# A change to a kernel

A Trainium2 kernel in raw Bass. Each change is traced through the code before it is run; then its result is given, and at the end why.

## The inputs

From the reference program:

~~~python
D_MODEL = 1024
BATCH = 1
SEQ = 256
DEPTH = 2
DEC_BATCH = 8
DEC_SEQ = 4
PAST_LEN = 2048
PAGE_SIZE = 128
CHUNK = 128
N_GROUPS_A = 8
D_A = 1024
GROUP_A = D_A // N_GROUPS_A
D_B = 1024
CONV_W = 3
D_PLE = 256
N_KEYS = 128
N_EXPERTS = N_KEYS * N_KEYS
PEER_HEADS = 8
D_QUERY = 256
D_HALF = D_QUERY // 2
TOPK = 16
PEER_BLOCK = 256
EPS = 1e-6
D_IN = 2 * D_A + 3 * D_B + 2 * D_MODEL
kernel_name = 'hybrid_gmlp_shortconv_peer_decoder_step'
_drawn_inputs = setup_inputs
def setup_inputs(seed: int = 0) -> dict:
    key = jax.random.key(seed)
    ks = jax.random.split(key, 32)
    f32 = jnp.float32
    nrm = lambda k, s, sc: (jax.random.normal(k, s, f32) * sc).astype(f32)
    gain = lambda k, s: 1.0 + 0.02 * jax.random.normal(k, s, f32)
    return {
        'x_prompt': nrm(ks[0], (BATCH, SEQ, D_MODEL), 1.0),
        'x_sample': nrm(ks[1], (DEC_BATCH, DEC_SEQ, D_MODEL), 1.0),
        'state_conv': nrm(ks[2], (DEPTH, DEC_BATCH, CONV_W - 1, D_B), 1.0),
        'p_prompt': nrm(ks[3], (DEPTH, BATCH, SEQ, D_PLE), 1.0),
        'p_sample': nrm(ks[4], (DEPTH, DEC_BATCH, DEC_SEQ, D_PLE), 1.0),
        'ln1': gain(ks[5], (DEPTH, D_MODEL)),
        'w_in': nrm(ks[6], (DEPTH, D_MODEL, D_IN), D_MODEL ** -0.5),
        'ln_v': gain(ks[7], (DEPTH, D_A)),
        'w_s': nrm(ks[8], (DEPTH, N_GROUPS_A, CHUNK, CHUNK), CHUNK ** -0.5),
        'b_s': gain(ks[9], (DEPTH, N_GROUPS_A, CHUNK)),
        'conv_w': nrm(ks[10], (DEPTH, CONV_W, D_B), CONV_W ** -0.5),
        'w_a': nrm(ks[11], (DEPTH, D_A, D_MODEL), D_A ** -0.5),
        'w_b': nrm(ks[12], (DEPTH, D_B, D_MODEL), D_B ** -0.5),
        'w_o': nrm(ks[13], (DEPTH, D_MODEL, D_MODEL), D_MODEL ** -0.5),
        'ln2': gain(ks[14], (DEPTH, D_MODEL)),
        'w_q': nrm(ks[15], (DEPTH, D_MODEL, PEER_HEADS * D_QUERY), D_MODEL ** -0.5),
        'k1': nrm(ks[16], (DEPTH, N_KEYS, D_HALF), D_HALF ** -0.5),
        'k2': nrm(ks[17], (DEPTH, N_KEYS, D_HALF), D_HALF ** -0.5),
        'u_tab': nrm(ks[18], (DEPTH, N_EXPERTS, D_MODEL), D_MODEL ** -0.5),
        'v_tab': nrm(ks[19], (DEPTH, N_EXPERTS, D_MODEL), PEER_HEADS ** -0.5),
        'ln3': gain(ks[20], (DEPTH, D_MODEL)),
        'w_pg': nrm(ks[21], (DEPTH, D_MODEL, D_MODEL), D_MODEL ** -0.5),
        'w_ple': nrm(ks[22], (DEPTH, D_PLE, D_MODEL), D_PLE ** -0.5),
        'ln_f': gain(ks[23], (D_MODEL,)),
    }
def setup_inputs(seed=0):
    import zlib
    import numpy as np
    out = dict(_drawn_inputs(seed))
    spreads = {}
    factors = {'ln3': 19.532, 'ln_f': 8.435}
    for name, (base, spread) in spreads.items():
        noise = np.random.default_rng([zlib.crc32(name.encode()), seed]).standard_normal(out[name].shape)
        drawn = base * np.exp(spread * noise) if base else spread * noise
        out[name] = __import__('jax').numpy.asarray(drawn.astype(out[name].dtype))
    for name, factor in factors.items():
        out[name] = (out[name] * factor).astype(out[name].dtype)
    return out
~~~

## The kernel

This version passes the check below. Parts that the changes do not touch are left out, as marked.

~~~python
import concourse.bass as bass
from concourse import mybir
from contextlib import ExitStack
P = 128
DEPTH = 2
D = 1024
C = D // P
SEQ, DEC_B, DEC_S = 256, 8, 4
DEC = DEC_B * DEC_S
T = SEQ + DEC
CHUNK = 128
GROUPS = 8
HEADS = 8
KEYS = 128
TOPK = 16
# ... lines 16 to 24 stand in the diff
Q_B = 16
Q_O = 18
Q_Q = 20
Q_U = 24
Q_V = Q_U + KEYS // 4
Q_PLE = Q_V + KEYS // 4
# ... lines 31 to 41 stand in the diff
EVACS = UNITS - KEYS
NORMS = 4
SQUARES = 4 * C
# ... lines 45 to 50 stand in the diff
U32 = mybir.dt.uint32
ALU = mybir.AluOpType
# ... lines 53 to 59 stand in the diff
        def sb(name, shape, dt, where=ctx):
            return where.enter_context(nc.sbuf_tensor(name, shape, dt))
        def sem(name):
            return ctx.enter_context(nc.semaphore(name))
# ... lines 64 to 66 left out
        h_hi = sb("h_hi", [P, C, T], F32R)
        h_lo = sb("h_lo", [P, C, T], F32R)
        gains = sb("gains", [P, DEPTH, 8, C], F32)
        iota = sb("iota", [P, P], F32)
        ident = sb("ident", [P, P], F32)
# ... lines 72 to 81 stand in the diff
        t_op = sb("t_op", [P, C, T], F32, front)
        b_hi = sb("b_hi", [P, C, T], F32R, front)
        b_lo = sb("b_lo", [P, C, T], F32R, front)
        ext = sb("ext", [P, C, EXT], F32, front)
# ... lines 86 to 88 left out
        ws = sb("ws", [P, GROUPS, CHUNK], F32, mixer)
        ws_blk = sb("ws_blk", [DEC, GROUPS, DEC], F32, mixer)
        bias = sb("bias", [1, GROUPS, T], F32, mixer)
        prev = sb("prev", [P, C, DEC_B, 2], F32, mixer)
# ... lines 93 to 110 stand in the diff
        cand = hit[:, 2:4, :, :]
        cand2 = row[:, :, :].rearrange("p (r h) (a b) -> p r (h a) b", r=2, b=TOPK)
# ... lines 113 to 124 stand in the diff
        lo = sem("lo")
        mm = sem("mm")
        mm_half = sem("mm_half")
        hi_half = sem("hi_half")
        lo_half = sem("lo_half")
        evac = sem("evac")
        passed = sem("passed")
# ... lines 132 to 141 left out
        back = sem("back")
# ... lines 143 to 161 left out
        sc_ok = sem("sc_ok")
        sc_in = sem("sc_in")
# ... lines 164 to 170 left out
        g_used = sem("g_used")
        iota_ok = sem("iota_ok")
        au_ok = sem("au_ok")
# ... lines 174 to 179 stand in the diff
        def sample(ap):
            return ap.rearrange("p c (b s) -> p c b s", b=DEC_B)
        def unit_ap(tensor, k):
            return tensor[:, bass.ds(k, 1), :].rearrange("p o n -> p (o n)")
        @block.sync
        def _(sp):
            quads = stream.rearrange("(q j) p n -> j q p n", j=4)
            sp.dma_start(gains[:, :, :, :], gains_in).then_inc(gains_got, 16)
            for c in range(0, C, 2):
                sp.dma_start(x[:, c:c + 2, :], x_in[:, c:c + 2, :]).then_inc(x_got[c // 2], 16)
# ... lines 190 to 196 left out
                    sp.dma_start(raw[:, j, :], src).then_inc(raw_in[j], 16)
            for j in range(2):
                sp.wait_ge(lo, DEPTH * UNITS + (j - 3))
# ... lines 200 to 205 stand in the diff
            pool.affine_select(ident[:, :], ident[:, :], [[-1, P]], ALU.is_equal, 0.0, base=0,
                               channel_multiplier=1).then_inc(const_pool, 1)
            def sum_chunks(n, order=range(C)):
                acc = sq[:, order[0], :]
                for k in range(1, C):
                    pool.wait_ge(sq_ok, n + k + 1)
                    a = pool.tensor_tensor(acc, acc, sq[:, order[k], :], ALU.add)
                    if k < C - 1:
                        pool.drain()
                a.then_inc(sum_ok, 1)
            with pool.Fori(0, DEPTH) as L:
                sum_chunks(L * SQUARES)
                pool.wait_ge(x_up, L * X_UPS + C)
                pool.sem_inc(passed, 1)
                pool.memset(ws_blk[:, :, :], 0.0)
                pool.drain()
                pool.dma_start(ws[:, :, :], ws_in[bass.ds(L, 1)].rearrange("o p g t -> (o p) g t")
                               ).then_inc(mixw_got, 16)
                pool.dma_start(bias[:, :, :], bias_in[bass.ds(L, 1)]).then_inc(mixw_got, 16)
# ... lines 225 to 234 left out
                pool.sem_inc(passed, 1)
# ... lines 236 to 239 left out
                pool.drain().then_inc(mixw_ok, 1)
# ... lines 241 to 263 left out
                pool.drain().then_inc(cx_ok, 1)
                pool.wait_ge(cx_ok, L + 1)
                pool.sem_inc(passed, 1)
                pool.dma_start(conv_out[bass.ds(L, 1)].rearrange("o p c s -> (o p) (c s)"),
                               flat(after[:, :, :])).then_inc(out_c, 16)
                pool.tensor_tensor(z[:, 16:24, :], z[:, 16:24, :], z[:, 24:32, :], ALU.add)
                pool.drain()
                pool.tensor_tensor(z[:, 16:24, :], z[:, 16:24, :], z[:, 0:8, :], ALU.add)
                pool.drain()
                pool.wait_ge(evac, L * EVACS + (4 + 4 * 10))
                pool.sem_inc(passed, 1)
                pool.tensor_tensor(z[:, 32:40, :], z[:, 32:40, :], z[:, 16:24, :], ALU.mult).then_inc(conv_ok, 1)
                pool.wait_ge(t_ok, L * T_OPS + 3 * C)
                pool.sem_inc(passed, 1)
# ... lines 278 to 280 left out
                pool.wait_ge(evac, L * EVACS + (4 + 4 * Q_Q))
                pool.sem_inc(passed, 1)
                pool.dma_start(x_keep, flat(x[:, :, :])).then_inc(kept, 16)
                pool.wait_ge(lo, L * UNITS + 4 * Q_U + 2)
                pool.sem_inc(passed, 1)
                pool.sem_inc(lo_half, 2)
# ... lines 287 to 289 left out
                with pool.Fori(0, U_TOP + U_ONLY) as i:
                    for j in range(4):
                        pool.wait_ge(hi_half, L * N_FINE + i * 4 + (j + 1))
# ... lines 293 to 309 stand in the diff
                pool.wait_ge(t_ok, DEPTH * T_OPS + (half + 1) * (C // 2))
                pool.dma_start(y_out[:, half * (C // 2):(half + 1) * (C // 2), :],
                               t_op[:, half * (C // 2):(half + 1) * (C // 2), :]).then_inc(out_y, 16)
            pool.wait_ge(out_v, 16 * DEPTH)
            pool.wait_ge(out_c, 16 * DEPTH)
            pool.wait_ge(kept, 16 * DEPTH)
            pool.wait_ge(out_y, 32)
        @block.scalar
        def _(act):
            for _ in range(4):
                act.nop().then_inc(evac, 1)
# ... lines 321 to 324 left out
            for c in range(C):
                act.wait_ge(x_got[c // 2], 16)
                act.activation(h_hi[:, c, :], x[:, c, :], ACT.Copy, scale=gains[:, 0, 0, c:c + 1]).then_inc(op_hi, 1)
            for j in range(2):
                act.wait_ge(raw_in[j], 16)
                act.activation(w_hi[:, j, :], raw[:, j, :], ACT.Copy).then_inc(hi, 1)
            for c in range(C):
                squares(c)
            with act.Fori(0, DEPTH) as L:
                q0 = act.snap(L * QUADS)
                u0 = act.snap(L * UNITS)
                def split(q, j):
                    act.wait_ge(raw_in[j], (q0 + q) * 16 + 16)
                    act.activation(w_hi[:, j % 2, :], raw[:, j, :], ACT.Copy).then_inc(hi, 1)
                def segment(q_first, quads, evacuate):
                    with act.Fori(0, quads) as i:
                        for j in range(4):
                            act.wait_ge(mm, u0 + i * 4 + (4 * q_first + j + 1))
                            evacuate(i, j).then_inc(evac, 1)
                            split(i + (q_first + (j + 2) // 4), (j + 2) % 4)
                def fine_segment(first, quads, beside=None):
                    with act.Fori(first, first + quads) as i:
                        for j in range(4):
                            k = (j + 2) % 4
                            act.wait_ge(mm_half, L * N_FINE + i * 4 + (j + 1))
                            act.wait_ge(raw_in[k], (q0 + i) * 16 + (16 * (Q_U + (j + 2) // 4) + 16))
                            act.activation(w_hi[:, k % 2, 0:D // 2], raw[:, k, 0:D // 2], ACT.Copy
                                           ).then_inc(hi_half, 1)
# ... lines 353 to 359 stand in the diff
                def bring_table(func):
                    act.activation(spare[:, :], eps[:, :], func)
                def mean_root(n):
                    bring_table(ACT.Sqrt)
                    act.wait_ge(ss_ok, L * NORMS + n)
                    act.activation(root[:, :], ps[:, 4, 0:T], ACT.Sqrt, bias=eps[:, 0:1],
                                   scale=1.0 / D).then_inc(rt_ok, 1)
                def upper(dst, src, scale=1.0):
                    act.activation(dst, src, ACT.Copy, scale=scale).then_inc(op_hi, 1)
                def gain(kind, c):
                    return gains[:, :, :, :].rearrange("p l k c -> p (l k c)")[:, bass.ds(L * (8 * C) + kind * C + c, 1)]
                def emptied(n):
                    act.wait_ge(evac, L * EVACS + (n + 5))
# ... lines 373 to 376 left out
                def step(q, j):
                    act.wait_ge(mm, u0 + q * 4 + (j + 1))
                    split(q + (j + 2) // 4, (j + 2) % 4)
# ... lines 380 to 393 left out
                act.drain()
# ... lines 395 to 409 left out
                for k in range(3):
                    act.wait_ge(tr_ok, L * 3 + (k + 1))
                    for half in range(2):
                        rows = P if k < 2 else DEC
# ... lines 414 to 424 left out
                act.sem_inc(passed, 1)
# ... lines 426 to 442 left out
                step(Q_Q, 2)
                step(Q_Q, 3)
                with act.Fori(0, 2) as i:
                    for j in range(4):
                        step(i + (Q_Q + 1), j)
                        act.wait_ge(t_ok, L * T_OPS + i * 4 + (3 * C + j + 1))
                        upper(unit_ap(h_hi, i * 4 + j), unit_ap(t_op, i * 4 + j))
# ... lines 450 to 496 stand in the diff
                        mat_upper(KEYS - 1, 3)
                def gained(k):
                    act.wait_ge(x_up, L * X_UPS + (C + k + 1))
                    upper(b_hi[:, LATE_FIRST[k], :], x[:, LATE_FIRST[k], :], gain(3, LATE_FIRST[k]))
# ... lines 501 to 504 left out
                for j in range(4):
# ... lines 506 to 508 left out
                    a.then_inc(evac, 1)
# ... lines 510 to 533 left out
            act.wait_ge(ss_ok, DEPTH * NORMS + 1)
            act.activation(root[:, :], ps[:, 4, 0:T], ACT.Sqrt, bias=eps[:, 0:1], scale=1.0 / D).then_inc(rt_ok, 1)
        @block.vector
        def _(dve):
            dve.memset(ones[:, :], 1.0).then_inc(const_dve, 1)
            dve.memset(ident[:, :], 1.0).then_inc(const_dve, 1)
# ... lines 540 to 543 left out
            dve.sem_inc(x_up, C)
            for c in range(C):
                dve.wait_ge(op_hi, c + 1)
                dve.scalar_tensor_tensor(out=h_lo[:, c, :], in0=x[:, c, :], scalar=gains[:, 0, 0, c:c + 1],
                                         in1=h_hi[:, c, :].bitcast(F32), op0=ALU.mult, op1=ALU.subtract
                                         ).then_inc(op_lo, 1)
            for j in range(2):
                dve.wait_ge(hi, j + 1)
# ... lines 552 to 557 stand in the diff
                    dve.wait_ge(hi, u0 + q * 4 + (j + 1))
                    dve.tensor_tensor(w_lo[:, j % 2, :], raw[:, j, :], w_hi[:, j % 2, :].bitcast(F32),
                                      ALU.subtract).then_inc(lo, 1)
                def ahead(q, j):
                    split(q + (j + 2) // 4, (j + 2) % 4)
                def segment(q_first, quads):
                    dve.sem_inc(passed, 1)
# ... lines 565 to 569 left out
                def evacuated(quads):
                    dve.wait_ge(evac, L * EVACS + (4 + 4 * quads))
                def inverse_root(n):
                    dve.wait_ge(rt_ok, L * NORMS + n)
                    dve.reciprocal(root[:, :], root[:, :])
                    dve.drain()
                def normalised(kind, c, src):
                    dve.scalar_tensor_tensor(out=unit_ap(t_op, c), in0=unit_ap(src, c), scalar=gain(kind, c),
                                             in1=root[:, :], op0=ALU.mult, op1=ALU.mult).then_inc(t_ok, 1)
# ... lines 579 to 587 left out
                def evacuate(q, j, dst, factor):
                    dve.wait_ge(mm, u0 + q * 4 + (j + 1))
                    dve.tensor_tensor(dst, ps[:, j, 0:T], factor, ALU.mult).then_inc(evac, 1)
# ... lines 591 to 633 left out
                with dve.Fori(0, 2) as i:
                    for j in range(4):
# ... lines 636 to 638 left out
                        dve.tensor_tensor(unit_ap(t_op, i * 4 + j), unit_ap(t_op, i * 4 + j),
                                          unit_ap(z, i * 4 + (40 + j)), ALU.add).then_inc(t_ok, 1)
                        lower(i * 4 + (4 * C + j), i * 4 + j, h_hi, h_lo, t_op)
                for c in range(C):
                    dve.wait_ge(mm, u0 + (4 * Q_O + c + 1))
                    dve.tensor_tensor(x[:, c, :], x[:, c, :], ps[:, c % 4, 0:T], ALU.add).then_inc(evac, 1)
# ... lines 645 to 663 left out
                def top16(pairs):
                    for dst, idx, src, spare in pairs:
                        dve.max(dst[:, 0:8], src)
                    dve.drain()
# ... lines 668 to 670 left out
                    dve.drain()
                    for dst, idx, src, spare in pairs:
                        dve.max(dst[:, 8:16], spare)
                    dve.drain()
                    for dst, idx, src, spare in pairs:
# ... lines 676 to 682 stand in the diff
                    dve.tensor_copy(best2[:, :, :], best[:, :, :])
                    dve.tensor_copy(bestf[:, :, :], besti[:, :, :])
                    dve.drain()
                    firsts = best[:, :, :].rearrange("p (r h) k -> p r h k", h=2)
                    seconds = best2[:, :, :].rearrange("p (r h) k -> p r h k", h=2)
                    dve.tensor_tensor(cand[:, :, :, :], firsts[:, :, 0, :].unsqueeze(3).to_broadcast(grid),
                                      seconds[:, :, 1, :].unsqueeze(2).to_broadcast(grid), ALU.add)
                    dve.drain()
                    top16([(route[:, 2, r0 + r, :], pick[:, r, :], flat(cand[:, r, :, :]),
                            flat(cand2[:, r, :, :])) for r in range(2)])
                    ranks = pick2[:, :, :].rearrange("p (r h) k -> p r h k", h=2)
                    dve.tensor_scalar(ranks[:, :, 0, :], pick[:, :, :], 4, None, ALU.logical_shift_right)
                    dve.tensor_scalar(ranks[:, :, 1, :], pick[:, :, :], 15, None, ALU.bitwise_and)
# ... lines 696 to 704 stand in the diff
                                      bestf[:, :, :].unsqueeze(2).to_broadcast(grid), ALU.mult)
# ... lines 706 to 717 stand in the diff
                                  ALU.subtract)
                dve.drain().then_inc(top_ok, 1)
                dve.wait_ge(ex_ok, L + 1)
                dve.tensor_reduce(total[:, :], route[:, 2, :, :], AX.X, ALU.add)
                dve.drain()
                dve.reciprocal(inverse, total[:, :])
                dve.drain()
# ... lines 725 to 733 stand in the diff
                    grid = [P, 2, P]
                    dve.tensor_tensor(hot2[:, k:k + 2, :], iota_ps.unsqueeze(1).to_broadcast(grid),
                                      routeT[:, 1, bass.ds(g * GROUP + k, 2)].unsqueeze(2).to_broadcast(grid),
                                      ALU.is_equal)
                    for t in (k, k + 1):
                        h = dve.tensor_scalar(hot1[:, t, :], iota_ps, routeT[:, 0, bass.ds(g * GROUP + t, 1)],
# ... lines 740 to 746 stand in the diff
                        for half in range(2):
                            dve.wait_ge(g_ok, 2 * (L * N_GROUPS + g) + (half + 1))
                            if not (last and k == PER_QUAD - 1):
                                one_hots(g + 1, half)
                        dve.wait_ge(evac, L * EVACS + i * 4 + (4 * (Q_U + U_TOP + U_ONLY) + 4 + tiles))
                        part = mat[:, :, bass.ds(g * GROUP, GROUP)]
                        dve.tensor_tensor(part, part, ps[:, 4 + k % 2, :].rearrange("p (k e) -> p e k", k=GROUP),
                                          ALU.mult).then_inc(g_used, 1)
                        if k in tile_after:
                            j = tile_after[k]
# ... lines 757 to 763 stand in the diff
                dve.wait_ge(ones_ok, L + 1)
                dve.sem_inc(passed, 1)
                evacuated(Q_U + U_TOP + U_ONLY)
                one_hots(0, 0)
                one_hots(0, 1)
                dve.drain()
                with dve.Fori(0, U_MIX - 1) as i:
                    spread(i)
# ... lines 772 to 790 stand in the diff
                    if j == 0:
                        mat_lower(KEYS - 1, 3)
                dve.wait_ge(mm, u0 + 4 * Q_PLE)
                dve.wait_ge(back, L * 16 + 16)
                dve.sem_inc(passed, 1)
                for k, c in enumerate(LATE_FIRST):
                    if k == 4:
                        ahead(Q_PLE - 1, 3)
                    dve.tensor_tensor(x[:, c, :], x[:, c, :], ps[:, c, 0:T], ALU.add).then_inc(x_up, 1)
# ... lines 800 to 803 left out
                def gate(c):
                    dve.wait_ge(sig, L * C + (c + 1))
                    dve.tensor_tensor(z[:, 8 + c, :], z[:, 8 + c, :], z[:, c, :], ALU.mult).then_inc(plus, 1)
                def add_gated(c):
                    dve.wait_ge(plus, L * C + (c + 1))
                    dve.tensor_tensor(x[:, c, :], x[:, c, :], z[:, 8 + c, :], ALU.add).then_inc(x_up, 1)
# ... lines 810 to 836 left out
        def _(pe):
# ... lines 838 to 842 left out
            with pe.Fori(0, DEPTH) as L:
                u0 = pe.snap(L * UNITS)
                e0 = pe.snap(L * EVACS)
                def product(out, j, col, rhs_hi, rhs_lo, first, last):
                    wh = w_hi[:, j % 2, col:col + P]
                    wl = w_lo[:, j % 2, col:col + P]
                    pe.matmul(out, wh, rhs_hi, start=first, stop=False)
                    pe.matmul(out, wh, rhs_lo, start=False, stop=False)
                    return pe.matmul(out, wl, rhs_hi, start=False, stop=last)
# ... lines 852 to 908 left out
                segment(Q_O + 1, 1)
                first_quad(Q_Q, 5 * C, a_hi=b_hi, a_lo=b_lo, squares=3)
# ... lines 911 to 925 stand in the diff
                def fine_segment(first, quads):
                    pe.sem_inc(passed, 1)
                    with pe.Fori(first, first + quads) as i:
                        for j in range(4):
                            pe.wait_ge(evac, e0 + i * 4 + (4 * Q_U + j + 1))
                            for c in range(C):
                                if c == 0:
                                    pe.wait_ge(lo_half, L * (N_FINE + 2) + i * 4 + (j + 1))
# ... lines 934 to 959 stand in the diff
                            if done in groups_at:
                                pe.wait_ge(g_used, L * N_GROUPS + i * PER_QUAD + (k + 1))
                                for t in range(GROUP):
                                    if t % 2 == 0:
                                        pe.wait_ge(hot_ok, 2 * (L * N_GROUPS + i * PER_QUAD) + (2 * k + t // 2 + 1))
# ... lines 965 to 968 left out
                                k += 1
                def expert_unit(q, j, e, first=False, last=False):
# ... lines 971 to 977 stand in the diff
                with pe.Fori(1, KEYS // 4 - 1) as i:
# ... lines 979 to 984 stand in the diff
                    pe.wait_ge(lo, u0 + (4 * Q_PLE + j + 1))
                    if j < 2:
                        pe.wait_ge(x_up, L * X_UPS + (C + 2 + 2 * j))
                    else:
                        pe.wait_ge(evac, e0 + (4 * (Q_PLE - KEYS // 4) + j + 3))
# ... lines 990 to 998 left out
def kernel(x_prompt, x_sample, state_conv, p_prompt, p_sample, ln1, w_in, ln_v, w_s, b_s, conv_w, w_a, w_b,
# ... lines 1000 to 1003 left out
    def lay(a):
        return np.ascontiguousarray(np.asarray(a))
# ... lines 1006 to 1009 left out
    at = {n: i * 1024 for i, n in enumerate(["u", "v", "b", "c", "x", "ga", "gb"])}
    stream = np.empty((DEPTH * UNITS, P, D), np.float32)
# ... lines 1012 to 1041 left out
    bs = np.asarray(b_s)
    bias = np.concatenate([bs, bs] + [bs[:, :, 0:DEC_S]] * DEC_B, axis=2)
    keys = np.stack([np.asarray(k1).transpose(0, 2, 1), np.asarray(k2).transpose(0, 2, 1)], axis=2)
# ... lines 1045 to 1050 stand in the diff
        "gains_in": gains,
        "ws_in": lay(wsT),
        "ws_blk_in": lay(wsT[:, 0:DEC_S, :, 0:DEC_S]),
# ... lines 1054 to 1062 left out
    got = run_bass_kernel_spmd(nc, [arrays], core_ids=[0]).results[0]
    y = got["y_out"].transpose(2, 1, 0).reshape(T, D)
    after = got["conv_out"]
# ... lines 1066 to 1069 left out
~~~

## The check

Each version is built for the chip and then run in the instruction-level simulator with its race detector on. The run must end, and the outputs must be finite and agree with the reference within bounds. A version can fail by a data race, a semaphore race, a deadlock, NaN or inf, wrong values, a read of memory that it has not written, or a refusal by the build. The simulator fills memory that was never written with NaN and refuses most reads of bytes that still belong to an earlier tile.

## Change 1, to the kernel above

~~~diff
--- before.py
+++ after.py
@@ -16,9 +16,14 @@
 D_PLE = 256
 CP = D_PLE // P
 EPS = 1e-6
-TT = 96
-NT = T // TT
-ROUTES = NT * HEADS
+TILES = SEQ // P
+PER_BLOCK = P // DEC
+S_BLOCKS = HEADS // PER_BLOCK
+BLOCKS = S_BLOCKS + TILES * HEADS
+PAIRS = BLOCKS // 2
+PICKS = S_BLOCKS * TOPK
+RING = 3
+N_EXPERTS = KEYS * KEYS
 EXT = 2 + SEQ + DEC_B * (2 + DEC_S)
 SEGS = ["v", "u", "c", "x", "b", "ga", "gb"]
 Q_A = 14
@@ -31,11 +36,11 @@
 Q_PG = Q_PLE + 1
 QUADS = Q_PG + 2
 UNITS = 4 * QUADS
-U_MIX = 12
+U_MIX = 16
 GROUP = 4
-N_GROUPS = T // GROUP
+N_GROUPS = SEQ // GROUP
 PER_QUAD = N_GROUPS // U_MIX
-U_ONLY = 4
+U_ONLY = 3
 U_TOP = KEYS // 4 - U_ONLY - U_MIX
 N_FINE = 4 * (U_TOP + U_ONLY)
 E_MIX = 4 * (U_TOP + U_ONLY)
@@ -45,6 +50,8 @@
 LATE_FIRST = [4, 5, 6, 7, 0, 1, 2, 3]
 PREPS = 8 * C + CP
 T_OPS = 4 * C
+HALF = KEYS // 8
+X_UNITS = C * T // SEQ
 X_UPS = 2 * C
 F32 = mybir.dt.float32
 F32R = mybir.dt.float32r
@@ -53,7 +60,7 @@
 ACT = mybir.ActivationFunctionType
 AX = mybir.AxisListType
 LOWEST = -3.0e38
-def hybrid_trunk(nc, stream, x_in, pe_in, conv_in, gains_in, ws_in, ws_blk_in, bias_in, keys_in,
+def hybrid_trunk(nc, stream, u_rows, x_in, pe_in, conv_in, gains_in, ws_in, ws_blk_in, bias_in, keys_in,
                  y_out, conv_out, v_out):
     ctx = ExitStack()
     with ctx:
@@ -72,10 +79,11 @@
         ones = sb("ones", [P, P], F32)
         eps = sb("eps", [P, 1], F32)
         spare = sb("spare", [P, 1], F32)
-        routeT = sb("routeT", [P, 3, T], F32)
-        hot1 = sb("hot1", [P, 4, P], F32)
-        hot2 = sb("hot2", [P, 4, P], F32)
-        act_u = sb("act_u", [P, 2, T], F32)
+        routeT = sb("routeT", [P, 3, SEQ], F32)
+        hot = sb("hot", [P, 2, 4, P], F32)
+        pe_op = sb("pe_op", [P, CP, T], F32)
+        fold = sb("fold", [P, DEC], F32)
+        row_base = sb("row_base", [P, 2], F32)
         front = ExitStack()
         x = sb("x", [P, C, T], F32, front)
         z = sb("z", [P, 7 * C, T], F32, front)
@@ -93,18 +101,29 @@
         after = sb("after", [P, C, 2 + 2 * DEC_B], F32, mixer)
         taps = sb("taps", [P, 3, C], F32, mixer)
         mixer.close()
+        front.close()
         routing = ExitStack()
-        scores = sb("scores", [TT, ROUTES, 2, KEYS], F32, routing)
-        row = sb("row", [TT, 4, KEYS], F32, routing)
-        best = sb("best", [TT, 4, TOPK], F32, routing)
-        besti = sb("besti", [TT, 4, TOPK], U32, routing)
-        hit = sb("hit", [TT, 4, TOPK, TOPK], F32, routing)
-        pick = sb("pick", [TT, 2, TOPK], U32, routing)
-        route = sb("route", [TT, 3, ROUTES, TOPK], F32, routing)
-        total = sb("total", [TT, ROUTES], F32, routing)
+        sb("below", [P, 4 * U_TOP, SEQ], F32, routing)
+        scores = sb("scores", [P, BLOCKS, 2, KEYS], F32, routing)
+        row = sb("row", [P, 4, KEYS], F32, routing)
+        best = sb("best", [P, 4, TOPK], F32, routing)
+        besti = sb("besti", [P, 4, TOPK], U32, routing)
+        hit = sb("hit", [P, 4, TOPK, TOPK], F32, routing)
+        pick = sb("pick", [P, 2, TOPK], U32, routing)
+        route = sb("route", [P, 3, BLOCKS, TOPK], F32, routing)
         routing.close()
-        front.close()
-        mat = sb("mat", [P, KEYS, T], F32)
+        mat = sb("mat", [P, KEYS, SEQ], F32)
+        ring2 = sb("ring2", [P, 2, D], F32)
+        acc = sb("acc", [P, D], F32)
+        xs = sb("xs", [P, D], F32)
+        rows = sb("rows", [P, 2, PICKS], U32)
+        expert = sb("expert", [P, PICKS], F32)
+        share = sb("share", [P, PICKS], F32)
+        act_s = sb("act_s", [P, PICKS], F32)
+        total = sb("total", [P, BLOCKS], F32)
+        hot1 = hot[:, 0, :, :]
+        hot2 = hot[:, 1, :, :]
+        ring = [ring2[:, 0, :], ring2[:, 1, :], hot[:, :, :, :].rearrange("p a t k -> p (a t k)")]
         sq = ext[:, :, 0:T]
         keys = z[:, 5 * C, 0:2 * KEYS].rearrange("p (h k) -> p h k", h=2)
         cut = hit[:, 0:2, :, :].rearrange("p r (h a) b -> p (r h) (a b)", h=2)
@@ -113,12 +132,12 @@
         ps = ctx.enter_context(nc.psum_tensor("ps", [P, 8, 512], F32))
         iota_ps = ps[:, 7, 0:P]
         def small(at, n):
-            return ps[0:TT, 6, at:at + n]
+            return ps[:, 6, at:at + n]
         bestf = small(0, 64).rearrange("p (h k) -> p h k", h=4)
         best2 = small(64, 64).rearrange("p (h k) -> p h k", h=4)
         pick2 = small(128, 64).bitcast(U32).rearrange("p (h k) -> p h k", h=4)
         pickf = small(192, 64).rearrange("p (h k) -> p h k", h=4)
-        inverse = small(256, ROUTES)
+        inverse = small(256, BLOCKS)
         x_keep = nc.dram_tensor("x_keep", (P, C * T), F32, kind="Internal").ap()
         raw_in = [sem(f"raw_in{j}") for j in range(4)]
         hi = sem("hi")
@@ -174,6 +193,14 @@
         ones_ok = sem("ones_ok")
         m_hi = sem("m_hi")
         m_lo = sem("m_lo")
+        fold_ok = sem("fold_ok")
+        xs_ok = sem("xs_ok")
+        rows_ok = sem("rows_ok")
+        ring_in = [sem(f"ring_in{r}") for r in range(RING)]
+        ring_used = sem("ring_used")
+        dots_ok = sem("dots_ok")
+        gelu_s = sem("gelu_s")
+        share_ok = sem("share_ok")
         block = ctx.enter_context(nc.Block())
         def flat(ap):
             return ap.rearrange("p a b -> p (a b)")
@@ -200,6 +227,7 @@
                 sp.dma_start(raw[:, j, :], quads[j, 0]).then_inc(raw_in[j], 16)
         @block.gpsimd
         def _(pool):
+            v_rows = stream.rearrange("k p n -> (k p) n")
             pool.iota(iota[:, :], [[1, P]], base=0, channel_multiplier=0,
                       allow_small_or_imprecise_dtypes=True).then_inc(const_pool, 1)
             pool.wait_ge(const_dve, 3)
@@ -293,17 +321,31 @@
                         lower((j + 2) % 4, 0, D // 2).then_inc(lo_half, 1)
                         pool.wait_ge(hi, L * UNITS + i * 4 + (4 * Q_U + j + 3))
                         lower((j + 2) % 4, D // 2, D).then_inc(lo, 1)
+                def gather(k):
+                    table, at = (u_rows, 0) if k < PICKS else (v_rows, 1)
+                    if k >= RING:
+                        pool.wait_ge(ring_used, L * (2 * PICKS) + (k - RING + 1))
+                    pool.indirect_dma_start(ring[k % RING], None, table,
+                                            bass.IndirectOffsetOnAxis(ap=rows[:, at, k % PICKS:k % PICKS + 1], axis=0)
+                                            ).then_inc(ring_in[k % RING], 16)
+                pool.wait_ge(rows_ok, L + 1)
+                pool.sem_inc(passed, 1)
+                for k in range(RING - 1):
+                    gather(k)
                 with pool.Fori(Q_V - U_MIX, Q_V) as q:
                     for j in range(4):
                         pool.wait_ge(hi, L * UNITS + q * 4 + (j + 3))
                         lower((j + 2) % 4, 0, D).then_inc(lo, 1)
                 pool.wait_ge(evac, L * EVACS + (4 + 4 * Q_V))
                 pool.sem_inc(passed, 1)
-                pool.dma_start(act_u[:, :, :], pe_in[bass.ds(L, 1)].rearrange("o p c t -> (o p) c t")
+                pool.dma_start(pe_op[:, :, :], pe_in[bass.ds(L, 1)].rearrange("o p c t -> (o p) c t")
                                ).then_inc(pe_got, 16)
-                pool.wait_ge(m_lo, L * KEYS + C)
+                gather(RING - 1)
+                pool.wait_ge(m_lo, L * KEYS + X_UNITS)
                 pool.sem_inc(passed, 1)
                 pool.dma_start(flat(x[:, :, :]), x_keep).then_inc(back, 16)
+                for k in range(RING, 2 * PICKS):
+                    gather(k)
                 sum_chunks(L * SQUARES + 3 * C, LATE_FIRST)
             sum_chunks(DEPTH * SQUARES)
             for half in range(2):
@@ -353,7 +395,7 @@
                             act.wait_ge(mm, u0 + i * 4 + (4 * Q_U + j + 1))
                             act.activation(w_hi[:, k % 2, D // 2:D], raw[:, k, D // 2:D], ACT.Copy
                                            ).then_inc(hi, 1)
-                            act.activation(unit_ap(mat, i * 4 + j), ps[:, j, 0:T], ACT.Gelu_apprx_tanh
+                            act.activation(unit_ap(mat, i * 4 + j), ps[:, j, 0:SEQ], ACT.Gelu_apprx_tanh
                                            ).then_inc(evac, 1)
                             if beside is not None:
                                 beside(i * 4 + j)
@@ -450,47 +492,55 @@
                 for j in range(4):
                     step(Q_Q + 3, j)
                 act.wait_ge(out_c, L * 16 + 16)
-                for g in range(ROUTES // 2):
-                    act.wait_ge(sc_ok, L * (ROUTES // 2) + (g + 1))
+                act.wait_ge(xs_ok, L + 1)
+                for half in range(2):
+                    act.activation(xs[:, half * 512:half * 512 + 512], ps[:, 4 + half, :], ACT.Copy)
+                for g in range(PAIRS):
+                    act.wait_ge(sc_ok, L * PAIRS + (g + 1))
                     act.activation(scores[:, 2 * g:2 * g + 2, :, :].rearrange("p a b k -> p (a b k)"),
-                                   ps[0:TT, 4 + g % 4, :], ACT.Copy).then_inc(sc_in, 1)
+                                   ps[:, 6 + g % 2, :], ACT.Copy).then_inc(sc_in, 1)
                 act.drain()
                 act.activation(iota_ps, iota[:, :], ACT.Copy).then_inc(iota_ok, 1)
                 act.wait_ge(kept, L * 16 + 16)
                 bring_table(ACT.Gelu_apprx_tanh)
-                fine_segment(0, U_TOP)
+                def one_tiles(e, n):
+                    return act.activation(mat[:, bass.ds(e, n), :].rearrange("p o t -> p (o t)"),
+                                          ones[:, 0:1].to_broadcast([P, n * SEQ]), ACT.Copy)
+                fine_segment(0, 1)
+                fine_segment(1, U_TOP - 1, lambda u: one_tiles(u + (KEYS - 4 * U_TOP), 1))
                 act.wait_ge(top_ok, L + 1)
                 act.activation(route[:, 2, :, :], route[:, 2, :, :], ACT.Exp).then_inc(ex_ok, 1)
                 bring_table(ACT.Gelu_apprx_tanh)
-                def one_tiles(e, n):
-                    return act.activation(mat[:, bass.ds(e, n), :].rearrange("p o t -> p (o t)"),
-                                          ones[:, 0:1].to_broadcast([P, n * T]), ACT.Copy)
-                per_unit = (KEYS - E_MIX) // (4 * U_ONLY)
-                fine_segment(U_TOP, U_ONLY - 1,
-                             lambda u: one_tiles((u - 4 * U_TOP) * per_unit + E_MIX, per_unit))
+                fine_segment(U_TOP, U_ONLY - 1)
                 act.wait_ge(rT_in, L + 1)
                 act.sem_inc(passed, 1)
+                below = (KEYS - 4 * (U_TOP - 1) - E_MIX) // 4
                 fine_segment(U_TOP + U_ONLY - 1, 1,
-                             lambda u: one_tiles((u - 4 * U_TOP) * per_unit + E_MIX, per_unit))
+                             lambda u: one_tiles((u - (E_MIX - 4)) * below + E_MIX, below))
                 act.drain().then_inc(ones_ok, 1)
                 with act.Fori(0, U_MIX) as i:
                     for j in range(4):
                         step(i + (Q_U + U_TOP + U_ONLY), j)
-                        act.activation(ps[:, j, 0:T], ps[:, j, 0:T], ACT.Gelu_apprx_tanh).then_inc(au_ok, 1)
+                        act.activation(ps[:, j, 0:SEQ], ps[:, j, 0:SEQ], ACT.Gelu_apprx_tanh).then_inc(au_ok, 1)
                 def mat_upper(e, j):
-                    act.activation(h_hi[:, j, :], unit_ap(mat, e), ACT.Copy).then_inc(m_hi, 1)
+                    act.activation(h_hi[:, j, 0:SEQ], unit_ap(mat, e), ACT.Copy).then_inc(m_hi, 1)
                 act.wait_ge(g_used, L * N_GROUPS + (N_GROUPS + 2))
                 for j in range(3):
                     mat_upper(j, j)
                 act.wait_ge(evac, L * EVACS + (4 + 4 * Q_V))
                 act.sem_inc(passed, 1)
-                with act.Fori(0, KEYS // 4 - 1) as i:
-                    for j in range(4):
-                        step(i + Q_V, j)
-                        mat_upper(i * 4 + (j + 3), (j + 3) % 4)
+                def expert_quads(first, last):
+                    with act.Fori(first, last) as i:
+                        for j in range(4):
+                            step(i + Q_V, j)
+                            mat_upper(i * 4 + (j + 3), (j + 3) % 4)
+                expert_quads(0, HALF)
+                act.wait_ge(dots_ok, L + 1)
+                act.activation(act_s[:, :], act_s[:, :], ACT.Gelu_apprx_tanh).then_inc(gelu_s, 1)
+                expert_quads(HALF, KEYS // 4 - 1)
                 act.wait_ge(pe_got, L * 16 + 16)
                 for c in range(CP):
-                    upper(h_hi[:, 4 + c, :], act_u[:, c, :])
+                    upper(h_hi[:, 4 + c, :], pe_op[:, c, :])
                 for j in range(4):
                     step(Q_PLE - 1, j)
                     if j == 0:
@@ -552,6 +602,14 @@
                 dve.tensor_tensor(w_lo[:, j, :], raw[:, j, :], w_hi[:, j, :].bitcast(F32),
                                   ALU.subtract).then_inc(lo, 1)
             dve.wait_ge(const_pool, 2)
+            dve.tensor_tensor(fold[:, :], ident[:, 0:DEC], ident[:, DEC:2 * DEC], ALU.add)
+            dve.drain()
+            for b in range(2, PER_BLOCK):
+                dve.tensor_tensor(fold[:, :], fold[:, :], ident[:, b * DEC:b * DEC + DEC], ALU.add)
+                dve.drain()
+            dve.memset(row_base[:, 0:1], 0.0)
+            dve.memset(row_base[:, 1:2], 4.0 * Q_V * P)
+            dve.drain().then_inc(fold_ok, 1)
             with dve.Fori(0, DEPTH) as L:
                 u0 = dve.snap(L * UNITS)
                 def split(q, j):
@@ -676,7 +734,7 @@
                         dve.max_index(idx[:, 8:16], dst[:, 8:16], spare)
                     dve.drain()
                 def choose(pair):
-                    grid = [TT, 2, TOPK, TOPK]
+                    grid = [P, 2, TOPK, TOPK]
                     r0 = 2 * pair
                     top16([(best[:, h, :], besti[:, h, :], scores[:, r0 + h // 2, h % 2, :], cut[:, h, :])
                            for h in range(4)])
@@ -696,9 +754,9 @@
                     dve.drain()
                     dve.tensor_copy(pickf[:, :, :], pick2[:, :, :])
                     dve.drain()
-                    grid = [TT, 4, TOPK, TOPK]
+                    grid = [P, 4, TOPK, TOPK]
                     dve.tensor_tensor(hit[:, :, :, :], pickf[:, :, :].unsqueeze(3).to_broadcast(grid),
-                                      iota[0:TT, 0:TOPK].unsqueeze(1).unsqueeze(1).to_broadcast(grid),
+                                      iota[:, 0:TOPK].unsqueeze(1).unsqueeze(1).to_broadcast(grid),
                                       ALU.is_equal)
                     dve.drain()
                     dve.tensor_tensor(hit[:, :, :, :], hit[:, :, :, :],
@@ -706,12 +764,22 @@
                     dve.drain()
                     for r in range(2):
                         dve.tensor_reduce(route[:, 0:2, r0 + r, :], hit[:, 2 * r:2 * r + 2, :, :], AX.X, ALU.add)
-                dve.wait_ge(sc_in, L * (ROUTES // 2) + ROUTES // 2)
+                dve.wait_ge(sc_in, L * PAIRS + PAIRS)
                 dve.sem_inc(passed, 1)
-                for pair in range(ROUTES // 2):
+                choose(0)
+                dve.drain()
+                dve.scalar_tensor_tensor(out=expert[:, :], in0=flat(route[:, 0, 0:S_BLOCKS, :]), scalar=float(KEYS),
+                                         in1=flat(route[:, 1, 0:S_BLOCKS, :]), op0=ALU.mult, op1=ALU.add)
+                dve.drain()
+                for k in range(2):
+                    dve.tensor_scalar(rows[:, k, :], expert[:, :], row_base[:, k:k + 1], None, ALU.add)
+                dve.drain().then_inc(rows_ok, 1)
+                dve.tensor_scalar(row_base[:, 0:1], row_base[:, 0:1], float(N_EXPERTS), None, ALU.add)
+                dve.tensor_scalar(row_base[:, 1:2], row_base[:, 1:2], float(UNITS * P), None, ALU.add)
+                for pair in range(1, PAIRS):
                     choose(pair)
                 dve.drain()
-                of_all = [TT, ROUTES, TOPK]
+                of_all = [P, BLOCKS, TOPK]
                 dve.tensor_copy(inverse, route[:, 2, :, 0])
                 dve.drain()
                 dve.tensor_tensor(route[:, 2, :, :], route[:, 2, :, :], inverse.unsqueeze(2).to_broadcast(of_all),
@@ -725,9 +793,10 @@
                 dve.tensor_tensor(route[:, 2, :, :], route[:, 2, :, :], inverse.unsqueeze(2).to_broadcast(of_all),
                                   ALU.mult)
                 dve.drain().then_inc(rt_w, 1)
+                dve.tensor_copy(share[:, :], flat(route[:, 2, 0:S_BLOCKS, :]))
                 dve.wait_ge(rT_ok, L + 1)
                 for k in range(3):
-                    dve.tensor_copy(routeT[:, k, :], ps[:, 4 + k, 0:T])
+                    dve.tensor_copy(routeT[:, k, :], ps[:, 4 + k, 0:SEQ])
                 dve.drain().then_inc(rT_in, 1)
                 def one_hots(g, half):
                     k = 2 * half
@@ -740,7 +809,7 @@
                                               routeT[:, 2, bass.ds(g * GROUP + t, 1)], ALU.is_equal, ALU.mult)
                     h.then_inc(hot_ok, 1)
                 def spread(i, last=False):
-                    tile_after = {1: 0, 3: 1, 4: 2, 5: 3}
+                    tile_after = {0: 0, 1: 1, 2: 2, 3: 3}
                     tiles = 0
                     for k in range(PER_QUAD):
                         g = i * PER_QUAD + k
@@ -757,7 +826,7 @@
                             dve.wait_ge(au_ok, L * (4 * U_MIX) + i * 4 + (j + 1))
                             dve.wait_ge(g_used, L * N_GROUPS + g + 3)
                             tile = unit_ap(mat, i * 4 + (E_MIX + j))
-                            dve.tensor_tensor(tile, tile, ps[:, j, 0:T], ALU.mult).then_inc(evac, 1)
+                            dve.tensor_tensor(tile, tile, ps[:, j, 0:SEQ], ALU.mult).then_inc(evac, 1)
                             tiles += 1
                 dve.wait_ge(iota_ok, L + 1)
                 dve.sem_inc(passed, 1)
@@ -772,19 +841,49 @@
                 spread(U_MIX - 1, last=True)
                 def mat_lower(e, j):
                     dve.wait_ge(m_hi, L * KEYS + e + 1)
-                    dve.tensor_tensor(h_lo[:, j, :], unit_ap(mat, e), h_hi[:, j, :].bitcast(F32),
+                    dve.tensor_tensor(h_lo[:, j, 0:SEQ], unit_ap(mat, e), h_hi[:, j, 0:SEQ].bitcast(F32),
                                       ALU.subtract).then_inc(m_lo, 1)
                 for j in range(3):
                     mat_lower(j, j)
                 dve.wait_ge(lo, u0 + 4 * Q_V + 2)
                 dve.sem_inc(passed, 1)
-                with dve.Fori(0, KEYS // 4 - 1) as i:
+                def landed(k):
+                    before = (2 * PICKS - k % RING + RING - 1) // RING
+                    dve.wait_ge(ring_in[k % RING], L * (16 * before) + 16 * (k // RING + 1))
+                def dot(k):
+                    landed(k)
+                    dve.tensor_tensor_reduce(out=ring[k % RING], in0=ring[k % RING], in1=xs[:, :], scale=1.0,
+                                             scalar=0.0, op0=ALU.mult, op1=ALU.add, accum_out=act_s[:, k:k + 1]
+                                             ).then_inc(ring_used, 1)
+                def weighted(k):
+                    landed(k)
+                    w = act_s[:, k - PICKS:k - PICKS + 1]
+                    if k == PICKS:
+                        dve.tensor_scalar(acc[:, :], ring[k % RING], w, None, ALU.mult).then_inc(ring_used, 1)
+                    else:
+                        dve.wait_ge(ring_used, L * (2 * PICKS) + k)
+                        dve.scalar_tensor_tensor(out=acc[:, :], in0=ring[k % RING], scalar=w, in1=acc[:, :],
+                                                 op0=ALU.mult, op1=ALU.add).then_inc(ring_used, 1)
+                k = 0
+                for i in range(KEYS // 4 - 1):
                     for j in range(4):
                         ahead(i + Q_V, j)
                         mat_lower(i * 4 + (j + 3), (j + 3) % 4)
+                        if j % 2 and 0 < i and k < 2 * PICKS:
+                            if k < PICKS:
+                                dot(k)
+                            else:
+                                weighted(k)
+                            k += 1
+                            if k == PICKS:
+                                dve.drain().then_inc(dots_ok, 1)
+                    if k == PICKS:
+                        dve.wait_ge(gelu_s, L + 1)
+                        dve.tensor_tensor(act_s[:, :], act_s[:, :], share[:, :], ALU.mult)
+                        dve.drain()
                 for c in range(CP):
                     dve.wait_ge(op_hi, L * PREPS + (7 * C + c + 1))
-                    dve.tensor_tensor(h_lo[:, 4 + c, :], act_u[:, c, :], h_hi[:, 4 + c, :].bitcast(F32),
+                    dve.tensor_tensor(h_lo[:, 4 + c, :], pe_op[:, c, :], h_hi[:, 4 + c, :].bitcast(F32),
                                       ALU.subtract).then_inc(op_lo, 1)
                 for j in range(3):
                     ahead(Q_PLE - 1, j)
@@ -911,15 +1010,26 @@
                 segment(Q_Q + 1, 3, b_hi, b_lo)
                 pe.wait_ge(keys_got, L * 16 + 16)
                 pe.wait_ge(evac, e0 + (4 + 4 * (Q_Q + 4)))
-                for r in range(ROUTES):
-                    g, tile, head = r // 2, r // HEADS, r % HEADS
-                    if r % 2 == 0 and g >= 4:
-                        pe.wait_ge(sc_in, L * (ROUTES // 2) + (g - 3))
+                for c in range(C):
+                    m = pe.transpose(ps[:, 4 + c // 4, c % 4 * P:c % 4 * P + P],
+                                     t_op[:, c, SEQ:T].unsqueeze(1).to_broadcast([P, PER_BLOCK, DEC]), ident[:, :])
+                m.then_inc(xs_ok, 1)
+                for r in range(BLOCKS):
+                    g = r // 2
+                    if r % 2 == 0 and g >= 2:
+                        pe.wait_ge(sc_in, L * PAIRS + (g - 1))
                     for half in range(2):
                         at = r % 2 * 2 * KEYS + half * KEYS
-                        m = pe.matmul(ps[0:TT, 4 + g % 4, at:at + KEYS],
-                                      z[:, 2 * head + half, tile * TT:tile * TT + TT], keys[:, half, :],
-                                      start=True, stop=True)
+                        if r < S_BLOCKS:
+                            for b in range(PER_BLOCK):
+                                m = pe.matmul(ps[b * DEC:b * DEC + DEC, 6 + g % 2, at:at + KEYS],
+                                              z[:, 2 * (r * PER_BLOCK + b) + half, SEQ:T], keys[:, half, :],
+                                              start=True, stop=True)
+                        else:
+                            tile, head = (r - S_BLOCKS) // HEADS, (r - S_BLOCKS) % HEADS
+                            m = pe.matmul(ps[:, 6 + g % 2, at:at + KEYS],
+                                          z[:, 2 * head + half, tile * P:tile * P + P], keys[:, half, :],
+                                          start=True, stop=True)
                     if r % 2:
                         m.then_inc(sc_ok, 1)
                 operand(7 * C)
@@ -934,26 +1044,27 @@
                                 if c == C // 2:
                                     m.then_inc(mm_half, 1)
                                     pe.wait_ge(lo, u0 + i * 4 + (4 * Q_U + j + 1))
-                                m = product(ps[:, j, 0:T], j, c * P, h_hi[:, c, :], h_lo[:, c, :],
+                                m = product(ps[:, j, 0:SEQ], j, c * P, h_hi[:, c, 0:SEQ], h_lo[:, c, 0:SEQ],
                                             c == 0, c == C - 1)
                             m.then_inc(mm, 1)
                 fine_segment(0, U_TOP + U_ONLY - 1)
                 pe.wait_ge(rt_w, L + 1)
                 for k in range(3):
-                    for tile in range(NT):
-                        m = pe.transpose(ps[:, 4 + k, tile * TT:tile * TT + TT],
-                                         route[:, k, tile * HEADS:tile * HEADS + HEADS, :].rearrange("p r k -> p (r k)"),
-                                         ident[0:TT, 0:TT])
+                    for tile in range(TILES):
+                        r = S_BLOCKS + tile * HEADS
+                        m = pe.transpose(ps[:, 4 + k, tile * P:tile * P + P],
+                                         route[:, k, r:r + HEADS, :].rearrange("p r k -> p (r k)"), ident[:, :])
                 m.then_inc(rT_ok, 1)
                 fine_segment(U_TOP + U_ONLY - 1, 1)
                 with pe.Fori(0, U_MIX) as i:
-                    groups_at = [5, 10, 16, 21, 26, 31]
+                    groups_at = [7, 15, 23, 31]
                     done, k = 0, 0
                     for j in range(4):
                         pe.wait_ge(lo, u0 + i * 4 + (4 * (Q_U + U_TOP + U_ONLY) + j + 1))
                         pe.wait_ge(evac, e0 + i * 4 + (4 * (Q_U + U_TOP + U_ONLY) + j + 1))
                         for c in range(C):
-                            m = product(ps[:, j, 0:T], j, c * P, h_hi[:, c, :], h_lo[:, c, :], c == 0, c == C - 1)
+                            m = product(ps[:, j, 0:SEQ], j, c * P, h_hi[:, c, 0:SEQ], h_lo[:, c, 0:SEQ],
+                                        c == 0, c == C - 1)
                             if c == C - 1:
                                 m.then_inc(mm, 1)
                             done += 1
@@ -971,7 +1082,7 @@
                     pe.wait_ge(lo, u0 + q * 4 + (j + 1))
                     pe.wait_ge(m_lo, L * KEYS + e + 1)
                     for c in range(C):
-                        m = product(ps[:, c, 0:T], j, c * P, h_hi[:, j, :], h_lo[:, j, :], first, last)
+                        m = product(ps[:, c, 0:SEQ], j, c * P, h_hi[:, j, 0:SEQ], h_lo[:, j, 0:SEQ], first, last)
                     m.then_inc(mm, 1)
                 for j in range(4):
                     expert_unit(Q_V, j, j, first=(j == 0))
@@ -979,6 +1090,12 @@
                     for j in range(4):
                         expert_unit(i + Q_V, j, i * 4 + j)
                 for j in range(4):
+                    if j == 2:
+                        pe.wait_ge(ring_used, (L + 1) * (2 * PICKS))
+                        pe.wait_ge(fold_ok, 1)
+                        for c in range(C):
+                            pe.matmul(ps[:, c, SEQ:T], acc[:, c * P:c * P + P], fold[:, :], start=False, stop=False,
+                                      skip_group_check=True)
                     expert_unit(Q_PLE - 1, j, KEYS - 4 + j, last=(j == 3))
                 operand(7 * C + CP)
                 for j in range(4):
@@ -1045,6 +1162,7 @@
     conv = np.asarray(state_conv).reshape(DEPTH, DEC_B, 2, C, P).transpose(0, 4, 3, 1, 2)
     arrays = {
         "stream": stream,
+        "u_rows": lay(np.asarray(u_tab).reshape(DEPTH * N_EXPERTS, D)),
         "x_in": tokens(x_prompt, x_sample),
         "pe_in": lay(np.stack([tokens(p_prompt[l], p_sample[l]) for l in range(DEPTH)])),
         "conv_in": lay(conv),
~~~

### Trace

1. Hunks in order.
- Constants: TILES=2, PER_BLOCK=128//32=4, S_BLOCKS=2, BLOCKS=18, PAIRS=9, PICKS=32, RING=3, U_MIX=16, U_ONLY=3, so U_TOP=13. N_GROUPS=64, PER_QUAD=4, HALF=16, X_UNITS=8·288/256=9.
- SBUF: routeT shrinks, and hot, pe_op, fold and row_base are new. `front.close()` moves ahead of `routing`, which gains the placeholder "below". mat narrows to SEQ columns. ring2, acc, xs, rows, expert, share and act_s are new.
- `small` covers 128 partitions, and eight kinds of semaphore are added.
- Pool: gathers into `ring`; pe_op replaces act_u; the x reload waits for 9 units.
- ACT: xs from banks 4-5, scores from banks 6-7, one_tiles moved, Gelu of act_s.
- DVE: fold and row_base, expert rows after `choose(0)`, share copy, dots and weighted sums inside an unrolled loop.
- PE: broadcast transposes, score blocks, SEQ-wide products, the fold matmul.
- Host: `u_rows`.

2. Space. raw, w_hi and w_lo are presumably among lines 64-66 left out, at 16384+8192+8192 = 32768 bytes by their uses. h_hi and h_lo add 18432, gains 512, iota/ident/ones 1536, eps and spare 8, routeT 3072, hot 4096, pe_op 2304, fold 128, row_base 8, mat 131072, ring2 8192, acc and xs 8192, rows 256, the three [P,32] arrays 384, total 72. The sum is 211032 bytes. The Trainium skill's SBUF page gives about 208 KiB usable, 212992. It fits by about 1.9 KiB if nothing permanent is hidden, so no refusal follows from this.

3. Overlay. Offsets count from the base of front. x takes 8·288·4 = 9216, so z spans 9216..73728 in units of 1152. t_op spans 73728..82944. "below" takes 4·13·256·4 = 53248, and scores follows at 53248, one block being 2·128·4 = 1024 bytes, ending at 71680. Before the change routing was opened with front still live, so scores lay beyond z. Now scores lies inside z.
Which z units are still live while scores is written? Queries are z[0..15], ending at 9216+16·1152 = 27648, which is clear. Keys is `keys = z[:, 5 * C, 0:2 * KEYS]`, unit 40, at 9216+46080 = 55296 through 56320. Scores pair g begins at 53248+2048g, so pair 1 begins at 55296. Its first block covers exactly the keys bytes.

4. Is the keys read ordered against that write? PE for g=0 and g=1 waits for nothing and increments sc_ok to 2. ACT at g=1 waits `sc_ok >= 2`, then writes scores[:, 2:4]. PE at g=2 waits `sc_in >= 1`, which is pair 0 only, then reads `keys[:, half, :]`. Nothing places that read against ACT's write of pair 1. At g=3 PE waits `sc_in >= 2`, meaning pair 1 has landed, and reads keys already replaced by scores. g=8 is the same. The overlap is therefore unordered at g=2 and wrong from g=3. If the allocator packed downward instead, scores would cover roughly z units 2 to 17, the queries, with the same kind of conflict.

5. Other overlaid buffers. row ends at 73728; best, besti, hit, pick and route reach about 81920 inside t_op. DVE writes them after `sc_in >= 9`. The transposes of t_op precede the score matmuls on PE, and the xs wait precedes ACT's copies. These are ordered.

6. Score banks. PE at g reuses bank 6+g%2 after `sc_in >= g-1`, the evacuation of pair g-2: g=2 needs 1, g=8 needs 7. Correct. The sample blocks write partitions b·32 with M=32 and disjoint quadrants, and N=128 at offsets 0..384 of 512 columns. `start=True` clears bits, yet each region is a single matmul, so data survive.

7. Transposes. The broadcast input [P,4,32] against ident gives 128 rows. Banks 4 and 5 take 4·128 fp32 each. `m.then_inc(xs_ok, 1)` sits on the last; the TensorE page says matmuls complete in program order.

8. Expert indices. row_base column 0 goes 0 then 16384; column 1 starts at 4·Q_V·128 = 4·56·128 = 28672 and adds UNITS·128. All values are below 2^24, so fp32 is exact. rows is drained before `rows_ok`.

9. Ring semaphores. For slot 0, k=0,3,..63 gives 22 gathers; `before` = (64-0+2)//3 = 22. Slot 1: 65//3 = 21. Slot 2: 64//3 = 21. These agree. Pool waits `ring_used >= k-2`, so only one gather per slot is outstanding. gather(2) uses hot, after evac 4+4·Q_V, which follows the last spread. Ordered.

10. Do 64 uses take place? `for i in range(KEYS // 4 - 1)` runs i=0..30, and the test `j % 2 and 0 < i` admits two steps per trip from i=1. At i=1, k goes 0 to 2; at i=16 it reaches 32 and dots_ok fires; at i=30 it reaches 60. The lines from there to the PLE part are all printed and hold no further `weighted`. So ring_used ends layer 0 at 60.
PE before `expert_unit(..., j=2)` waits `ring_used >= 64`. Pool's gather(63) waits for 61. DVE's later wait, `mm >= u0 + 4 * Q_PLE`, needs PE to pass that point. This is a permanent stall on every schedule.

11. The remaining arithmetic. The fold matmul writes columns 256..287 without start. Unit 0's start cleared the whole bank's bits, by the PSUM page, so the first write replaces stale data and is legal. The mix: groups at 7,15,23,31 with tile_after {0..3} balance 4 groups and 4 tiles. one_tiles: fine_segment(1,12) has u=4..51 and writes tiles u+76 = 80..127; the final segment has below=(128-48-64)//4=4 and writes 64..79. All 64 upper tiles are set. Tiles 80 and up begin at offset 81920, above scores and route's main extent: route ends at 71680+2048+256+256+4096+128+3456 = 81920 exactly. Clean.

12. Weighing. Two faults stand. The ring count stalls layer 0 near its end. The keys overwrite occurs much earlier in layer 0, during the score matmuls, with ACT's write and PE's read of bytes 55296..56320 unordered. Both are present on every schedule. A race detector should meet the overlap first, provided the freed front region is reused from its base as "below" presumes. The forecast is a data race, with the hang as the main alternative.

Verdict before the run: it fails with a data race (chance of passing: 2 in 100).

### Result

The version was refused by the build.

~~~text
AssertionError: matmul: the stationary operand (lhsT) lowers to [[2304, 128], [0, 4], [1, 32]], which must be a [K, M] pattern with exactly one free dimension (got 3 dims including the partition dim); slice or rearrange lhsT so its free dims merge (the compiler back end: "RHS AP can only have one free dimension")
  line 1180, in kernel: hybrid_trunk(nc, *ins, *outs)
  line 935, in hybrid_trunk: @block.tensor
  line 1014, in _: m = pe.transpose(ps[:, 4 + c // 4, c % 4 * P:c % 4 * P + P],
~~~

## Trying a fix

The message gives the stationary operand as [[2304, 128], [0, 4], [1, 32]]: 128 partitions of `t_op`, then a step-0 repeat of 4 and a run of 32. Those two free dims cannot merge, and one is allowed. The new `to_broadcast([P, PER_BLOCK, DEC])` makes them. A repair must still fill partitions b*32 to b*32+31 with the same 32 tokens. Four transposes per chunk, each to its own 32 partitions, do so without a staging buffer. The other printed stationary operands merge. Steps 4 and 10 stand too: `keys` moves to z unit 24, outside queries and scores, and two weighted uses follow the loop. `0 < i` must go: ACT waits for `dots_ok` after quad 15, while DVE at i=16 needs the next `hi`.

~~~diff
--- before.py
+++ after.py
@@ -126,5 +126,5 @@
         ring = [ring2[:, 0, :], ring2[:, 1, :], hot[:, :, :, :].rearrange("p a t k -> p (a t k)")]
         sq = ext[:, :, 0:T]
-        keys = z[:, 5 * C, 0:2 * KEYS].rearrange("p (h k) -> p h k", h=2)
+        keys = z[:, 3 * C, 0:2 * KEYS].rearrange("p (h k) -> p h k", h=2)
         cut = hit[:, 0:2, :, :].rearrange("p r (h a) b -> p (r h) (a b)", h=2)
         cand = hit[:, 2:4, :, :]
@@ -870,5 +870,5 @@
                         ahead(i + Q_V, j)
                         mat_lower(i * 4 + (j + 3), (j + 3) % 4)
-                        if j % 2 and 0 < i and k < 2 * PICKS:
+                        if j % 2 and k < 2 * PICKS:
                             if k < PICKS:
                                 dot(k)
@@ -882,4 +882,6 @@
                         dve.tensor_tensor(act_s[:, :], act_s[:, :], share[:, :], ALU.mult)
                         dve.drain()
+                for k in range(k, 2 * PICKS):
+                    weighted(k)
                 for c in range(CP):
                     dve.wait_ge(op_hi, L * PREPS + (7 * C + c + 1))
@@ -1012,6 +1014,7 @@
                 pe.wait_ge(evac, e0 + (4 + 4 * (Q_Q + 4)))
                 for c in range(C):
-                    m = pe.transpose(ps[:, 4 + c // 4, c % 4 * P:c % 4 * P + P],
-                                     t_op[:, c, SEQ:T].unsqueeze(1).to_broadcast([P, PER_BLOCK, DEC]), ident[:, :])
+                    for b in range(PER_BLOCK):
+                        m = pe.transpose(ps[b * DEC:b * DEC + DEC, 4 + c // 4, c % 4 * P:c % 4 * P + P],
+                                         t_op[:, c, SEQ:T], ident[:, :])
                 m.then_inc(xs_ok, 1)
                 for r in range(BLOCKS):
~~~

Each transpose now has one free dim of 32 and writes one quadrant. Dots reach 32 at i=15, j=3, before DVE needs anything ACT holds back; the loop ends at 62 uses and the two added ones make 64. Unit 24 covers bytes 36864 to 37888, between queries and scores. The risks are a left-out line that still uses unit 24 or loads the keys by another name, SBUF space within 2 KiB of the limit, and faults that the refusal hid. A pass is slightly likelier than not. Chance of passing: 56 in 100.

The patched version was refused by the build.

~~~text
DOES NOT COMPILE: (Matmult: I-8983)Source Kernel "kernel:"File "kernel.py",line 1017 [INTERNAL_ERROR] [NCC_IBIR151] PSUM partition on transpose matrix multiplication outputs must be 0, got partition 32 instead!
[cut]
~~~

### A second try, on top of the first

The first fault is gone: the one-free-dim operands were accepted, but the patch fell short. The message says that a transpose's PSUM output must begin at partition 0 and got 32. Line 1017 is the patched `pe.transpose`; its output starts at `b * DEC`, which is 0 for b=0 and 32 for b=1, so the first chunk already breaks the rule. The repair must keep all four copies at partitions 0, 32, 64 and 96. An ordinary matmul computes lhsT.T @ rhs, so with the 32 token columns of `t_op` as lhsT and `ident` as rhs it gives the same [32, 128] block. The rule named covers transposes only, and the sample score blocks already use plain matmuls at those offsets. The printed `route` transposes write all partitions from 0 and stay.

~~~diff
--- before.py
+++ after.py
@@ -1015,6 +1015,6 @@
                 for c in range(C):
                     for b in range(PER_BLOCK):
-                        m = pe.transpose(ps[b * DEC:b * DEC + DEC, 4 + c // 4, c % 4 * P:c % 4 * P + P],
-                                         t_op[:, c, SEQ:T], ident[:, :])
+                        m = pe.matmul(ps[b * DEC:b * DEC + DEC, 4 + c // 4, c % 4 * P:c % 4 * P + P],
+                                      t_op[:, c, SEQ:T], ident[:, :], start=True, stop=True)
                 m.then_inc(xs_ok, 1)
                 for r in range(BLOCKS):
~~~

Each product is a single matmul with K=128, M=32 and N=128, in its own quadrant and columns. A later `start=True` in the bank clears bits, not data, and nothing accumulates there. The last one still increments `xs_ok`, after all the others. Multiplying by the identity in fp32 should keep the values well within bounds. What remains is a fault behind the refusal: the move of `keys`, the ring order, the SBUF total, or another rule of the build. Chance of passing: 62 in 100.

The patched version passed the check.

The run confirms that the build accepts the four identity matmuls per chunk and that the whole program passes the check; it was not run on a chip. The patch cures the fault, with 32 matmuls in place of 8 transposes. A contiguous copy of the repeated columns, transposed whole, would meet both rules too. "Steps 4 and 10 stand too" is loose: step 10's `ring_used` cannot reach 60. No run tested the `keys` or ring hunks alone, and unit 24 being free rests on left-out lines.

## Why change 1 failed

The build's messages give two rules. A stationary operand takes exactly one free dim, and by the TensorE page a transpose's data is that operand. A transpose's PSUM output must also start at partition 0, which the plain fp32 matmuls here need not. Change 1 broke only the first, with a step-0 repeat of 4 beside a run of 32; the first patch broke the second. Before the change both held: the `route` slices are contiguous over head and rank, so their free dims merge, and their outputs start at `ps[:, 4 + k, ...]`, partition 0.

On a chip. The build refuses this version, so no program exists and nothing reaches a chip.

The trace in hindsight. Step 7 failed. It noted "The broadcast input [P,4,32] against ident gives 128 rows", counted the output and the completion order, and took the operand as legal. Step 12 ranked only run-time faults, although a refusal precedes them all.

Behind the refusal stand three run-time faults by the code, none of which was run. The keys overlap of steps 3 and 4 recounts correctly if allocation restarts at the base of `front`. Step 10 is false where it lets `dots_ok` fire at i=16 and `ring_used` reach 60. After `expert_quads(0, HALF)` ACT has raised `hi` only to `u0 + 4 * (Q_V + 16) + 2` and waits for `dots_ok`. DVE at i=16, j=0 waits in `ahead` for one more, with 30 dots done. The two stall on each other there, and the shortfall of 4 uses lies behind that stall. Step 12 is therefore also false where it has the ring count stall layer 0 near its end. In the patched version the 32nd dot falls at i=15, j=3, and 62 uses in the loop with 2 after it give the 64 that PE awaits.

To carry over. When a change feeds a broadcast or multi-dim view to `pe.transpose` or as a matmul's `lhsT`, write out its step and count pairs and check that the free dims merge into one, and that a transpose's output starts at partition 0, before tracing any ordering.
